# A change to a kernel

A Trainium2 kernel in raw Bass. Each change is traced through the code before it is run; then its result is given, and at the end why.

## The inputs

From the reference program:

~~~python
D_MODEL = 1024
BATCH = 1
SEQ = 256
DEPTH = 2
DEC_BATCH = 8
DEC_SEQ = 4
PAST_LEN = 1024
PAGE_SIZE = 128
N_EVEN = (DEPTH + 1) // 2
N_ODD = DEPTH // 2
A_WIDTH = D_MODEL // 2
A_GROUPS = 8
CHUNK = 128
B_WIDTH = D_MODEL // 2
CONV_W = 31
C_HEADS = 16
KV_GROUPS = 4
HEAD_DIM = D_MODEL // C_HEADS
HPG = C_HEADS // KV_GROUPS
CMP_BLOCK = 32
CMP_STRIDE = 16
CMP_HID = 2 * HEAD_DIM
SEL_BLOCK = 64
N_SEL = 16
WINDOW = 512
WIN_Q_BLOCK = 128
SEL_Q_BLOCK = 32
N_BUCKETS = 32
MAX_DIST = 128
SCALE = HEAD_DIM ** -0.5
D_FF = ((8 * D_MODEL // 3 + 127) // 128) * 128
EPS = 1e-6
NEG = -1e30
FORCE = 1e6
kernel_name = 'hybrid_gmlp_conformer_nsa_step'
~~~

The reference program's inputs, by name, type and shape:

~~~text
x_prompt: float32 [1, 256, 1024]
x_sample: float32 [8, 4, 1024]
c_prompt: float32 [1, 1024]
c_sample: float32 [8, 1024]
cache_cmp_kv: float32 [80, 128, 1, 2, 4, 64]
cache_sel_kv: float32 [80, 128, 1, 2, 4, 64]
page_table: int32 [8, 8]
state_win_kv: float32 [1, 8, 512, 2, 4, 64]
state_conv: float32 [1, 8, 30, 512]
ada_w: float32 [2, 1024, 9216]
ada_b: float32 [2, 9216]
norm_g: float32 [2, 3, 1024]
ffn_w1: float32 [2, 2, 1024, 5632]
ffn_w2: float32 [2, 2, 2816, 1024]
even_w_in: float32 [1, 1024, 2048]
even_w_out: float32 [1, 1024, 1024]
gmlp_v_g: float32 [1, 512]
gmlp_ws: float32 [1, 8, 128, 128]
gmlp_bs: float32 [1, 8, 128]
conv_w: float32 [1, 31, 512]
conv_b: float32 [1, 512]
conv_ln_g: float32 [1, 512]
conv_ln_b: float32 [1, 512]
nsa_w_in: float32 [1, 1024, 2608]
nsa_w_out: float32 [1, 1024, 1024]
q_norm_g: float32 [1, 64]
k_norm_g: float32 [1, 64]
cmp_pe: float32 [1, 2, 32, 64]
cmp_w1: float32 [1, 2, 2048, 128]
cmp_w2: float32 [1, 2, 128, 64]
rel_bias: float32 [32, 16]
~~~

## The kernel

This version passes the check below. Parts that the changes do not touch are left out, as marked.

~~~python
import math
from contextlib import ExitStack
import numpy as np
import concourse.bass as bass
import concourse.mybir as mybir
F32 = mybir.dt.float32
F32R = mybir.dt.float32r
I32 = mybir.dt.int32
ALU = mybir.AluOpType
ACT = mybir.ActivationFunctionType
AX = mybir.AxisListType
P = 128
D = 1024
KD = D // P
NP_, NB, NT = 256, 8, 4
NS = NB * NT
# ... lines 17 to 20 left out
AW = 512
# ... lines 22 to 25 left out
UW = 256
# ... lines 27 to 31 left out
NCMP_S, NCMP_P = 63, 15
# ... lines 33 to 42 left out
ADA_UNITS = 3 * D // UW
# ... lines 44 to 49 left out
C_ID, C_BD, C_UP, C_BLK, C_GRP, C_HALF = 0, 128, 256, 384, 416, 544
C_OH, C_NEW, C_WIN, C_J = 546, 546 + 224, 546 + 224 + 128, 546 + 224 + 132
C_ANTI = C_J + 14
C_COLS = C_ANTI + P
# ... lines 54 to 90 left out
def emit(nc, a, out):
    with ExitStack() as ctx:
        at = [nc.sbuf_base + (-nc.sbuf_base) % 64]
        def sb(name, shape, dt=F32, where=None):
            size = int(np.prod(shape[1:])) * 4
            spot = where if where is not None else at
            h = nc.alloc_sbuf_tensor_at(name, shape, dt, offset=spot[0])
            spot[0] += size + (-size) % 64
            assert spot[0] <= nc.sbuf_usable_end, (name, spot[0])
            return h
        def sem(name):
            return ctx.enter_context(nc.semaphore(name))
        ps = ctx.enter_context(nc.psum_tensor("ps", [P, 8, 512], F32))
        const = sb("const", [P, C_COLS])
# ... lines 105 to 128 left out
        spot = [base]
# ... lines 130 to 133 left out
        spot = [base]
        xin = sb("xin", [P, 3, D], where=spot)
        rows = sb("rows", [P, 5, P], where=spot)
        spot = [base + (KF + 2) * T * 8 + 256]
        wT = sb("wT", [P, 8, P], where=spot)
        wS = sb("wS", [NS, 8, NS], where=spot)
        bsT = sb("bsT", [P, 4, P], where=spot)
        cS = sb("cS", [P, 4, NB, 34], where=spot)
        wsn = sb("wsn", [P, 8, P], where=spot)
        stn = sb("stn", [120, 2, AW], where=spot)
        vns = sb("vns", [NS, AW], where=spot)
        cst = sb("cst", [NS, 2, AW], where=spot)
        spot = [base]
# ... lines 147 to 154 left out
        spot = [base]
# ... lines 156 to 160 left out
        biasc = sb("biasc", [P, 64], where=spot)
        bnew = sb("bnew", [P, 4, NS], where=spot)
        gN = sb("gN", [P, 2, 48], where=spot)
# ... lines 164 to 170 stand in the diff
        assert spot[0] <= base + LATE_AT, spot[0] - base
        spot = [base + LATE_AT]
        gw = sb("gw", [P, KD, 48], where=spot)
# ... lines 174 to 193 left out
        kss = sb("kss", [NCMP_S, 12], where=d_spot)
        e_spot = [reuse]
        KS = [sb(f"KS{i}", [P, 528], where=e_spot) for i in range(2)]
# ... lines 197 to 203 stand in the diff
        kr = [sb(f"kr{i}", [P, 12, 256], where=f_spot) for i in range(2)]
        vr = [sb(f"vr{i}", [P, 12, 256], where=f_spot) for i in range(2)]
        assert f_spot[0] <= nc.sbuf_usable_end
        spot = [ada_at]
        w1c = sb("w1c", [P, 2, 16, P], where=spot)
        spot = [ada_at]
        S = sb("S", [P, 1664], where=spot)
        PTs = sb("PTs", [P, 15, P], where=spot)
        spot = [h_at]
        craw = [sb(f"craw{i}", [P, 4, 2, 256], where=spot) for i in range(2)]
        kcn = sb("kcn", [NCMP_S, 4, 2, HD], where=spot)
        assert spot[0] <= h_at + 8 * KD * T
        spot = [h_at]
        Ur = sb("Ur", [P, 16, 256], where=spot)
        spot = [h_at]
# ... lines 219 to 222 left out
        spot = [tmp_at]
        vcn = sb("vcn", [NCMP_S, NB, 4, HD], where=spot)
        hid = sb("hid", [P, 4, NCMP_S], where=spot)
        mix_landed = sem("mix_landed")
        const_landed, setup_landed = sem("const_landed"), sem("setup_landed")
        credits = sem("credits")
        ones_ready = sem("ones_ready")
        rows_turned = sem("rows_turned")
        vecs_ready = sem("vecs_ready")
        cT_ready = sem("cT_ready")
        x_turned = sem("x_turned")
        x_ready = sem("x_ready")
        raw_landed = [sem(f"raw_landed{s}") for s in range(2)]
        hi_done, lo_done, unit_used = sem("hi_done"), sem("lo_done"), sem("unit_used")
# ... lines 237 to 240 left out
        var_ready, std_ready = sem("var_ready"), sem("std_ready")
# ... lines 242 to 244 left out
        ws_turned, ws_ready, st_turned = sem("ws_turned"), sem("ws_ready"), sem("st_turned")
# ... lines 246 to 265 left out
        group_ready, scored, negmax, exped, scaled, p_turned, pt_ready, pc_ready, o_summed, o_taken = (
            sem(n) for n in ("group_ready", "scored", "negmax", "exped", "scaled", "p_turned", "pt_ready",
# ... lines 268 to 282 left out
        MIX_LANDED = 16 * (4 + NT * NB)
        ident = const[:, C_ID:C_ID + P]
# ... lines 285 to 291 left out
        uses, count = [0, 0], {}
        order = [0] + [x for f in range(4) for x in (ADA_IN_W1[f], ADA_IN_W2[f]) if x is not None]
        previous = [None, None]
        before = {}
        n = 0
        for third in order:
            for u in range(ADA_UNITS):
# ... lines 299 to 301 left out
                count[third, u] = 16 * uses[s]
                before[third, u] = previous[s]
                previous[s] = n
# ... lines 305 to 310 stand in the diff
            eng.sem_inc(passed[name], 1)
        block = ctx.enter_context(nc.Block())
        @block.sync
        def _(sp):
            sp.dma_start(const[:, :], a["consts"]).then_inc(const_landed, 16)
            def send(n, parity, src, k, at_=0):
# ... lines 317 to 326 left out
            def ffn(f):
                base = FFN_BASE[f]
                t1, t2 = ADA_IN_W1[f], ADA_IN_W2[f]
                with sp.Fori(0, HALF_PAIRS) as j:
                    send(base + 2 * j, 0, w1v[f][:, :, bass.ds(j * UW, UW)], KD)
# ... lines 332 to 356 left out
            def odd():
# ... lines 358 to 364 left out
                sp.wait_ge(ada_used, 6 * ADA_UNITS)
# ... lines 366 to 401 left out
        def _(pool):
# ... lines 403 to 491 left out
            pool.memset(ones[:, :], 1.0).then_inc(ones_ready, 1)
            pool.memset(cT[:, :, :], 0.0).then_inc(ones_ready, 1)
            pool.memset(rows[:, :, :], 0.0).then_inc(ones_ready, 1)
            pool.wait_ge(ones_ready, 3)
# ... lines 496 to 502 left out
            pool.dma_start(rows[0:KD, 4, :], a["c_prompt"].rearrange("b (c p) -> (b c) p", p=P)).then_inc(setup_landed, 16)
            pool.dma_start(rows[KD:KD * NC, 4, :], a["c_sample"].rearrange("b (c p) -> (b c) p", p=P)).then_inc(setup_landed, 16)
            pool.dma_start(xin[:, 0:2, :], a["x_prompt"][0].rearrange("(t p) d -> p t d", p=P)).then_inc(setup_landed, 16)
            pool.dma_start(xin[0:NS, 2, :], a["x_sample"].rearrange("b t d -> (b t) d")).then_inc(setup_landed, 16)
            pool.dma_start(wsn[:, :, :], a["gmlp_ws"][0].rearrange("g t s -> t g s")).then_inc(mix_landed, 16)
            for h in range(2):
                src = a["gmlp_bs"][0, h:8:2, :].rearrange("(i g) t -> i g t", i=1).to_broadcast([64, 4, P])
                pool.dma_start(bsT[64 * h:64 * h + 64, :, :], src).then_inc(mix_landed, 16)
            pool.dma_start(stn[:, :, :], a["state_conv"][0].rearrange("(h b) w c -> (b w) h c", h=2)).then_inc(mix_landed, 16)
            pool.dma_start(ptab[:, :], a["page_table"].rearrange("(i b) j -> i (b j)", i=1)).then_inc(table_landed, 16)
            pool.memset(wS[:, :, :], 0.0).then_inc(ones_ready, 1)
            pool.wait_ge(ones_ready, 4)
            with nc.allow_non_contiguous_dma(reason="eight 4 x 4 blocks for each group"):
                for b in range(NB):
                    for t in range(NT):
                        pool.dma_start(wS[NT * b:NT * b + NT, :, NT * b + t],
                                       a["gmlp_ws"][0, :, t, 0:NT].rearrange("g s -> s g")).then_inc(mix_landed, 16)
# ... lines 520 to 539 left out
        def _(act):
            def split(n, parity):
                act.wait_ge(raw_landed[parity], (n - parity) * 8 + 16)
                act.wait_ge(unit_used, n + 1)
                nc.scalar.activation(wH[parity][:, :], raw[parity][:, :], ACT.Copy).then_inc(hi_done, 1)
            def take_ada(third, n):
                act.wait_ge(ada_used, n + 1)
                act.wait_ge(ada_turned, n + 1)
                nc.scalar.activation(mpart[:, :], ps[:, 6, 0:UW], ACT.Copy).then_inc(mpart_ready, 1)
            def ffn(f):
                base = FFN_BASE[f]
                t1, t2 = ADA_IN_W1[f], ADA_IN_W2[f]
                with act.Fori(0, HALF_PAIRS) as j:
# ... lines 553 to 561 left out
                    nc.scalar.activation(hidH[:, bass.ds(2 * j, 2), :], th[:, :, :], ACT.Copy).then_inc(hidhi_done, 1)
# ... lines 563 to 583 left out
            def norm(k):
                act.wait_ge(var_ready, STAT_OF[k] + 1)
                nc.scalar.activation(rowt[:, 1, :], rowt[:, 0, :], ACT.Sqrt).then_inc(std_ready, 1)
                for h in range(2):
                    act.wait_ge(y_ready, 2 * k + h + 1)
                    nc.scalar.activation(hH[:, 4 * h:4 * h + 4, :], tmp[:, 4 * h:4 * h + 4, :], ACT.Copy).then_inc(hhi_done, 1)
            def even():
# ... lines 591 to 603 left out
                act.wait_ge(var_ready, STAT_V + 1)
# ... lines 605 to 608 left out
                for t in range(2):
                    act.wait_ge(v_turned, t + 1)
                    nc.scalar.activation(vn[:, t, :], ps[:, 4 + t, :], ACT.Copy).then_inc(vn_ready, 1)
                act.wait_ge(v_turned, 3)
                nc.scalar.activation(vns[:, :], ps[0:NS, 6, :], ACT.Copy).then_inc(vn_ready, 1)
                act.wait_ge(mix_ready, 1)
                nc.scalar.activation(hH[:, 0:4, :], tmp[:, 0:4, :], ACT.Copy).then_inc(mixhi_done, 1)
                act.wait_ge(glu_turned, 1)
                nc.scalar.activation(cst[0:30, 0, :], ps[0:30, 4, :], ACT.Copy).then_inc(cst_ready, 1)
                nc.scalar.activation(cst[:, 1, :], ps[0:NS, 5, :], ACT.Copy).then_inc(cst_ready, 1)
                act.wait_ge(centred, 1)
                nc.scalar.activation(tmp[:, 4:8, :], acc[:, :, :], ACT.Square).then_inc(csq_done, 1)
                act.wait_ge(var_ready, STAT_LN + 1)
# ... lines 622 to 627 left out
                nc.scalar.activation(hH[:, 4:8, :], tmp[:, 4:8, :], ACT.Copy).then_inc(mixhi_done, 1)
# ... lines 629 to 635 left out
            def odd():
                act.wait_ge(gates_summed, 1)
                nc.scalar.activation(gT[:, :], ps[0:48, 6, 0:T], ACT.Sigmoid).then_inc(gate_ready, 1)
                with act.Fori(0, 5) as i:
                    for u in range(2):
                        act.wait_ge(unit_used, IN1 + 2 * i + u + 3)
                        split(IN1 + 2 * i + u + 2, u)
                        nc.scalar.activation(zT[:, bass.ds(4 * i + 2 * u, 2), :], ps[:, 2 * u:2 * u + 2, 0:T], ACT.Copy).then_inc(z_done, 1)
                for t in range(3):
                    act.wait_ge(kv_turned, t + 1)
                    b = 3 * (t % 2)
                    if t < 2:
                        nc.scalar.activation(kvn[:, t, :], ps[:, b:b + 3, :].rearrange("p b n -> p (b n)"), ACT.Copy).then_inc(kv_rows, 1)
                    else:
                        nc.scalar.activation(kvs[:, :], ps[0:NS, b:b + 3, :].rearrange("p b n -> p (b n)"), ACT.Copy).then_inc(kv_rows, 1)
# ... lines 651 to 661 left out
                nc.scalar.activation(peT[:, :], ps[:, 5, 0:32], ACT.Copy).then_inc(pe_copied, 1)
                act.wait_ge(peb_summed, 1)
                nc.scalar.activation(peb[:, :], ps[:, 5, 32:34], ACT.Copy).then_inc(peb_ready, 1)
                act.wait_ge(bias_summed, 1)
                nc.scalar.activation(bias[:, 0:896], ps[:, 6, 160:161].to_broadcast([P, 896]), ACT.Copy).then_inc(bias_ready, 1)
                nc.scalar.activation(bias[:, 896:1056], ps[:, 6, 0:160], ACT.Copy).then_inc(bias_ready, 1)
                nc.scalar.activation(biasc[:, 0:NCMP_S], ps[:, 6, 161:224], ACT.Copy).then_inc(bias_ready, 1)
                def take_pairs(b, v, done):
                    for n in (0, 2):
                        act.wait_ge(cre_turned, 8 * b + 4 * v + n + 5)
                        act.wait_ge(chid_summed, done)
                        nc.scalar.activation(XTs[v][:, :, P * n:P * n + P], ps[:, n, :].rearrange("p (g q) -> p g q", g=4),
                                             ACT.Copy).then_inc(xta_ready, 1)
# ... lines 675 to 683 left out
                def compressed(s, v, n, V, turned, K, ahead=None):
# ... lines 685 to 692 left out
                    if v == 1:
                        nc.scalar.activation(V, rows_, ACT.Copy).then_inc(ckv_taken, 1)
                    else:
# ... lines 696 to 699 left out
                        nc.scalar.activation(K, ps[:, 6, 0:512 if n == NCMP_P else 256].rearrange("p (g n) -> p g n", n=128)[:, :, 0:n],
                                             ACT.Copy).then_inc(kc_ready, 1)
# ... lines 702 to 705 left out
                with act.Fori(0, NB - 1) as b:
                    step(b, 0, False)
                    step(b, 1, False)
# ... lines 709 to 719 stand in the diff
                                                   accum_out=smallP[:, sl, 1, br:br + 1])
                    ins.then_inc(exped, 1)
                def turned_out(r, G):
# ... lines 723 to 734 stand in the diff
                    nc.scalar.activation(S[:, 1600:1663], S[:, 1600:1663], ACT.Exp, bias=smallS[:, 0:1],
                                         accum_out=smallS[:, 1:2]).then_inc(s_cexp, 1)
                    for b2 in range(2):
# ... lines 738 to 743 left out
                        for k in range(6):
                            act.wait_ge(kt_turned, 12 * i + 6 * b2 + k + 13)
                            nc.scalar.activation(KT[:, k // 3, 512 * (k % 3):512 * (k % 3) + 512], ps[:, 4 + k % 2, :], ACT.Copy).then_inc(kt_ready, 1)
# ... lines 747 to 749 left out
                    for k in range(4):
                        act.wait_ge(s_pturned, 4 * i + k + 1)
                        rows_, n = (P, 4) if k < 3 else (64, 3)
                        if k < 3:
                            nc.scalar.activation(PTs[:, 4 * k:4 * k + 4, :], ps[:, 4 + k % 2, :].rearrange("p (n q) -> p n q", n=4), ACT.Copy).then_inc(s_pready, 1)
                        else:
                            nc.scalar.activation(PTs[0:NS, 12:14, :], ps[0:NS, 5, 0:256].rearrange("p (n q) -> p n q", n=2), ACT.Copy).then_inc(s_pready, 1)
                            nc.scalar.activation(PTs[0:NCMP_S, 14, :], ps[0:NCMP_S, 5, 256:384], ACT.Copy).then_inc(s_pready, 1)
                act.wait_ge(s_done, 4)
                for h in range(2):
                    nc.scalar.activation(hH[:, 4 * h:4 * h + 4, :], zT[:, 4 * h:4 * h + 4, :], ACT.Copy).then_inc(ohi_done, 1)
                out_stage(OUT1, 4)
            def results():
                for t in range(3):
# ... lines 764 to 766 left out
                    nc.scalar.activation(xin[0:n, t, :], ps[0:n, b:b + 2, :].rearrange("p b n -> p (b n)"), ACT.Copy).then_inc(y_rows, 1)
            act.sem_inc(exped, 2)
            act.sem_inc(pt_ready, 2)
# ... lines 770 to 773 left out
            act.wait_ge(ones_ready, 3)
            nc.scalar.activation(cT[:, :, 0:NC], ps[:, 4, 0:KD * NC].rearrange("p (i k) -> p k i", k=KD), ACT.Silu).then_inc(cT_ready, 1)
            for c in range(KD):
                act.wait_ge(x_turned, c + 1)
                nc.scalar.activation(xT[:, c, :], ps[:, c % 4, 0:T], ACT.Copy).then_inc(x_ready, 1)
            act.wait_ge(x_ready, KD)
# ... lines 780 to 799 left out
        def _(dve):
            seen = [0]
            def link(ins):
# ... lines 803 to 815 left out
            def lower(n, parity):
                dve.wait_ge(hi_done, n + 1)
                nc.vector.tensor_tensor(wL[parity][:, :], raw[parity][:, :], wH[parity][:, :].bitcast(F32),
                                        ALU.subtract).then_inc(lo_done, 1)
            def finish_ada(third, u, n, ln):
                dve.wait_ge(ada_turned, n + 2)
                ln(nc.vector.tensor_reduce(msum[:, :, :],
                                           ps[:, 7, 0:256].rearrange("p (c j i) -> p c i j", c=2, j=4)[:, :, 0:NC, :],
                                           AX.X, ALU.add))
                bias = vecA[:, bass.ds(third * 24 + 2 * u, 2)].rearrange("p (c i) -> p c i", i=1).to_broadcast([P, 2, NC])
                dst = adaT[:, third, bass.ds(2 * u, 2), :]
                nc.vector.tensor_tensor(dst, msum[:, :, :], bias, ALU.add).then_inc(ada_done, 1)
            def pair_update(third, q, banks, n_last, ln):
                dve.wait_ge(unit_used, n_last + 3)
                g = adaT[:, third, :, :]
                for t in range(2):
                    x = xT[:, bass.ds(2 * q + t, 1), :]
                    ins = nc.vector.scalar_tensor_tensor(out=x[:, 0, 0:NP_], in0=ps[:, banks + t, 0:NP_],
# ... lines 834 to 840 left out
            def norm(k, ffn_gate):
                l, part = divmod(k, 3)
                A = adaT[:, k, :, :]
                dve.wait_ge(ms_ready, STAT_OF[k] + 1)
                nc.vector.tensor_scalar(rowt[:, 0, :], ps[:, 7, 0:T], 1.0 / D, EPS, ALU.mult, ALU.add).then_inc(var_ready, 1)
                dve.wait_ge(ada_done, ADA_UNITS * (k + 1) + 1)
                g = vecB[:, (3 * l + part) * 8:(3 * l + part) * 8 + 8].rearrange("p (c i) -> p c i", i=1).to_broadcast([P, KD, NC])
                nc.vector.scalar_tensor_tensor(out=gs[:, :, :], in0=A[:, 8:16, :], scalar=1.0, in1=g, op0=ALU.add, op1=ALU.mult)
                if ffn_gate:
                    nc.vector.tensor_scalar(A[:, 16:24, :], A[:, 16:24, :], 0.5, None, ALU.mult)
                dve.wait_ge(std_ready, STAT_OF[k] + 1)
                link(nc.vector.reciprocal(rowt[:, 2, :], rowt[:, 1, :]))
                for h in range(2):
                    c0, c1 = 4 * h, 4 * h + 4
                    y = tmp[:, c0:c1, :]
                    r = rowt[:, 2:3, :].to_broadcast([P, 4, T])
                    link(nc.vector.tensor_tensor(y, xT[:, c0:c1, :], r, ALU.mult))
                    for c in range(c0, c1):
                        nc.vector.tensor_scalar(tmp[:, c, 0:NP_], tmp[:, c, 0:NP_], gs[:, c, 0:1], A[:, c, 0:1],
                                                ALU.mult, ALU.add)
                    ys = y[:, :, NP_:T].rearrange("p c (b t) -> p c b t", t=NT)
                    wide = lambda v: v.rearrange("p c (b t) -> p c b t", t=1).to_broadcast([P, 4, NB, NT])
                    link(nc.vector.tensor_tensor(ys, ys, wide(gs[:, c0:c1, 1:NC]), ALU.mult))
                    nc.vector.tensor_tensor(ys, ys, wide(A[:, c0:c1, 1:NC]), ALU.add).then_inc(y_ready, 1)
                for h in range(2):
                    dve.wait_ge(hhi_done, 2 * k + h + 1)
                    nc.vector.tensor_tensor(hL[:, 4 * h:4 * h + 4, :], tmp[:, 4 * h:4 * h + 4, :],
                                            hH[:, 4 * h:4 * h + 4, :].bitcast(F32), ALU.subtract).then_inc(h_ready, 1)
# ... lines 869 to 911 left out
            def root(r, scale):
                dve.wait_ge(ms_ready, r + 1)
                nc.vector.tensor_scalar(rowt[:, 0, :], ps[:, 7, 0:T], scale, EPS, ALU.mult, ALU.add).then_inc(var_ready, 1)
                dve.wait_ge(std_ready, r + 1)
                link(nc.vector.reciprocal(rowt[:, 2, :], rowt[:, 1, :]))
            def even():
# ... lines 918 to 935 left out
                dve.wait_ge(vecs_ready, 4)
# ... lines 937 to 969 left out
                nc.vector.tensor_tensor(acc[:, :, :], acc[:, :, :], rowt[:, 2:3, :].to_broadcast([P, 4, T]), ALU.subtract).then_inc(centred, 1)
                root(STAT_LN, 1.0 / AW)
                nc.vector.tensor_tensor(acc[:, :, :], acc[:, :, :], rowt[:, 2:3, :].to_broadcast([P, 4, T]), ALU.mult).then_inc(ln_ready, 1)
# ... lines 973 to 982 left out
            def odd():
# ... lines 984 to 991 left out
                for pair in range(4):
                    tok = gcon[:, G_TOK + NS * pair:G_TOK + NS * pair + NS].rearrange("p (i t) -> p i t", i=1).to_broadcast([P, 3, NS])
                    ins = nc.vector.tensor_tensor(gm[:, pair, :, :], ps[:, 6, 128:224].rearrange("p (b t) -> p b t", b=3), tok, ALU.mult)
                link(ins)
                nc.vector.tensor_reduce(gR[:, :, :], gm[:, :, :, :], AX.X, ALU.add).then_inc(gates_ready, 1)
                for m in range(3):
# ... lines 998 to 1005 left out
                    else:
                        for h in range(2):
                            z = zT[:, 12 + 4 * h:14 + 4 * h, :]
                            ins = nc.vector.tensor_tensor(z, z, tmp[:, 4 + 2 * h:6 + 2 * h, :], ALU.mult)
# ... lines 1010 to 1021 left out
                def key_norm(turned, s, n, copies, ln):
# ... lines 1023 to 1028 left out
                    for i in range(copies):
                        dst = kcn[0:n, :, i, :] if copies == 2 else kcn[0:n, 0:2, :, :].rearrange("p a b d -> p (a b) d")
                        ins = nc.vector.tensor_tensor(dst, ps[0:n, 5, 0:256].rearrange("p (g d) -> p g d", g=4), r, ALU.mult)
# ... lines 1032 to 1045 left out
                key_norm(0, 0, NCMP_P, 2, link)
# ... lines 1047 to 1049 left out
                    step(b, 0, False, ln)
                    step(b, 1, False, ln)
                    ln.end()
# ... lines 1053 to 1067 stand in the diff
                    ln(nc.vector.tensor_scalar(f, smallP[:, sl, 1, :], 1e-30, None, ALU.max))
                    ln(nc.vector.reciprocal(f, f))
                    gate = gN[:, t, :].rearrange("p (b h) -> p b h", b=3)[:, :, bass.ds(8 * G + 2 * (r // 4) + r % 2, 1)].rearrange("p b i -> p (b i)")
                    ln(nc.vector.tensor_tensor(f, f, gate, ALU.mult))
                    for br, (c0, c1) in enumerate(((0, ncmp), (16, 16 + nk), (272, 272 + nk))):
                        ins = nc.vector.tensor_scalar(Pp[sl][:, c0:c1], Pp[sl][:, c0:c1], f[:, br:br + 1], None, ALU.mult)
                    ins.then_inc(scaled, 1)
                def turned_out(r, G):
                    t, sl = r // 2 % 2, r % 2
# ... lines 1077 to 1083 stand in the diff
                    dve.wait_ge(o_summed, 16 * G + r + 3)
                    nc.vector.tensor_copy(zT[half, bass.ds(4 * G + 2 * gp + chunk, 1), P * t:P * t + P],
                                          ps[half, 7, 0:P].rearrange("p (i q) -> p i q", i=1)).then_inc(o_taken, 1)
                dve.wait_ge(gates_ready, 1)
# ... lines 1088 to 1096 stand in the diff
                            take(r - 1, G)
                    take(15, G)
                    ln.end()
                col = lambda c, n=1: smallS[:, c:c + n]
                with dve.Fori(0, 4) as i:
# ... lines 1102 to 1107 left out
                    ln(nc.vector.tensor_reduce(col(9), sc, AX.X, ALU.max))
# ... lines 1109 to 1115 left out
                    ln(nc.vector.tensor_reduce(E, quad[:, :, 1:4], AX.X, ALU.add))
# ... lines 1117 to 1172 left out
            dve.sem_inc(pc_ready, 2)
# ... lines 1174 to 1181 left out
            dve.sem_inc(ada_done, 1)
            dve.wait_ge(rows_turned, 5)
            nc.vector.tensor_copy(vecA[:, 0:P], ps[:, 5, 0:P]).then_inc(vecs_ready, 1)
# ... lines 1185 to 1190 stand in the diff
                dve.wait_ge(ws_turned, h + 1)
                up = const[:, C_UP:C_UP + P].rearrange("p (i t) -> p i t", i=1).to_broadcast([P, 4, P])
                nc.vector.tensor_tensor(wT[:, 4 * h:4 * h + 4, :], ps[:, h, :].rearrange("p (g t) -> p g t", g=4), up, ALU.mult).then_inc(ws_ready, 1)
            blk = const[0:NS, C_BLK:C_BLK + NS].rearrange("p (i t) -> p i t", i=1).to_broadcast([NS, 8, NS])
            nc.vector.tensor_tensor(wS[:, :, :], wS[:, :, :], blk, ALU.mult).then_inc(ws_ready, 1)
# ... lines 1196 to 1207 stand in the diff
            norm(2, True)
            ffn(1)
            norm(3, True)
            ffn(2)
            norm(4, False)
            odd()
            norm(5, True)
            ffn(3)
        @block.tensor
        def _(pe):
# ... lines 1218 to 1230 left out
            def ada_unit(third, u, n, landed):
                pe.wait_ge(ada_landed[ada_slot[third, u]], landed)
                pe.wait_ge(mpart_ready, n + 1)
                for i in range(2):
                    for j in range(4):
                        k = 2 * j + i
                        mm = nc.tensor.matmul(ps[32 * j:32 * j + 32, 6, 0:UW], cT[:, k, :], ada[ada_slot[third, u]][:, k, :],
                                              start=(i == 0), stop=(i == 1), skip_group_check=True)
                mm.then_inc(ada_used, 1)
            def turn_ada(n):
                pe.wait_ge(mpart_ready, n + 2)
                pe.wait_ge(ada_done, n + 1)
                for c in range(2):
                    mm = nc.tensor.transpose(ps[:, 7, c * P:c * P + P], mpart[:, c * P:c * P + P], ident)
                mm.then_inc(ada_turned, 1)
            def sum_squares(k):
                pe.wait_ge(sq_done, 4 * (k + 1))
                pe.wait_ge(ada_done, 1 + ADA_UNITS * ADA_BEFORE_NORM[k])
                for c in range(KD):
                    mm = nc.tensor.matmul(ps[:, 7, 0:T], ones[:, :], tmp[:, c, :], start=(c == 0), stop=(c == KD - 1))
                mm.then_inc(ms_ready, 1)
            def ffn(f):
# ... lines 1253 to 1267 left out
                def pair(q, banks):
                    n = base + KF + 4 * q
                    pe.wait_ge(xupd_done, 4 * PAIR_STAGE[f] + q + 1)
                    for u in range(4):
                        pe.wait_ge(hid_done, HALF_PAIRS * (f + 1) + (1 if u == 3 else 0))
                        unit(n + u, u % 2, banks, W2CUT[u], W2CUT[u + 1], hidH, hidL, u == 0, u == 3)
                        if t2 is not None:
                            if u > 0:
                                turn_ada(first_ada[t2] + 3 * q + u - 1)
                            if u < 3:
                                per = 32 if u != 1 else 16
                                ada_unit(t2, u, first_ada[t2] + 3 * q + u, count[t2, u] + per * q)
                if t1 is not None:
                    turn_ada(first_ada[t1] + ADA_UNITS - 1)
# ... lines 1282 to 1284 left out
            def even():
                def project(i):
                    for u in range(2):
                        pe.wait_ge(zin_done, 2 * i + u + 1)
                        unit(IN0 + 2 * i + u, u, 2 * u, 0, KD, hH, hL, True, True)
                pe.wait_ge(h_ready, 4)
                with pe.Fori(0, 2) as i:
                    project(i)
                pe.wait_ge(vsq_done, 1)
                for c in range(4):
                    mm = nc.tensor.matmul(ps[:, 7, 0:T], ones[:, :], tmp[:, c, :], start=(c == 0), stop=(c == 3))
                mm.then_inc(ms_ready, 1)
                with pe.Fori(2, 4) as i:
                    project(i)
                pe.wait_ge(v_ready, 4)
                for t in range(2):
                    for c in range(4):
                        mm = nc.tensor.transpose(ps[:, 4 + t, c * P:c * P + P], vT[:, c, t * P:t * P + P], ident)
                    mm.then_inc(v_turned, 1)
                for c in range(4):
                    mm = nc.tensor.transpose(ps[0:NS, 6, c * P:c * P + P], vT[:, c, NP_:T], ident)
                mm.then_inc(v_turned, 1)
                pe.wait_ge(vn_ready, 3)
                pe.wait_ge(ws_ready, 7)
                pe.wait_ge(glu_ready, 4)
                for c in range(4):
                    for h in range(2):
                        o, ch = ps[64 * h:64 * h + 64, c, :], slice(c * P + 64 * h, c * P + 64 * h + 64)
                        for t in range(2):
                            nc.tensor.matmul(o[:, t * P:t * P + P], vn[:, t, ch], wT[:, 2 * c + h, :], start=True, stop=True)
                        mm = nc.tensor.matmul(o[:, NP_:T], vns[:, ch], wS[:, 2 * c + h, :], start=True, stop=True)
# ... lines 1316 to 1335 left out
            def odd():
                pe.wait_ge(late_landed, 16 * LATE)
                pe.wait_ge(h_ready, 10)
                pe.wait_ge(ada_done, 6 * ADA_UNITS + 1)
# ... lines 1340 to 1371 left out
                nc.tensor.matmul(ps[:, 6, 0:224], TE[:, :], const[:, C_OH:C_OH + 224], start=True, stop=True).then_inc(bias_summed, 1)
                nc.tensor.transpose(ps[:, 5, 0:32], perow[:, :], const[0:32, C_ID:C_ID + 32]).then_inc(pe_turned, 1)
# ... lines 1374 to 1393 left out
                def compress(s, v, n, pairs, turned, keys, copies, ahead=None):
# ... lines 1395 to 1407 left out
                    if v == 0:
# ... lines 1409 to 1414 left out
                        for g in range(4 if copies == 2 else 2):
                            mm = nc.tensor.transpose(ps[:, 6, P * g:P * g + n], flat[:, P * g:P * g + P], const[0:n, C_ID:C_ID + n])
# ... lines 1417 to 1428 left out
                def scores(r, G):
                    gp, chunk, t, sl = r // 8, r // 4 % 2, r // 2 % 2, r % 2
                    nk, ncmp, off = (P, 7, P) if t == 0 else (2 * P, NCMP_P, 0)
# ... lines 1432 to 1440 stand in the diff
                    nc.tensor.matmul(A[:, 0:16 + nk], q, KS[gp][half, 0:16 + nk], start=True, stop=False, skip_group_check=True)
                    nc.tensor.matmul(A[:, 16:16 + nk], anti, rel[:, off:off + nk], start=False, stop=False, skip_group_check=True)
                    c0 = off + 31
                    nc.tensor.matmul(A[:, 0:ncmp], anti, rel[:, c0:c0 + 16 * ncmp - 15:16], start=False, stop=True, skip_group_check=True)
                    nc.tensor.matmul(B[:, 16:16 + nk], q, KS[gp][half, 272:272 + nk], start=True, stop=False, skip_group_check=True)
                    nc.tensor.matmul(B[:, 16:16 + nk], anti, rel[:, off:off + nk], start=False, stop=True, skip_group_check=True).then_inc(scored, 1)
                def turn(r, G):
# ... lines 1448 to 1458 stand in the diff
                    pe.wait_ge(pt_ready, 16 * G + r + 3)
                    pe.wait_ge(pc_ready, 16 * G + r + 3)
                    pe.wait_ge(o_taken, 16 * G + r + 11)
                    o = ps[64 * sl:64 * sl + 64, 7, 0:P]
                    nc.tensor.matmul(o, VC[gp][0:ncmp, :], PC[sl][0:ncmp, :], start=True, stop=False, skip_group_check=True)
                    for br in range(2):
                        for k in range(tiles):
                            c = P * (tiles * br + k)
                            mm = nc.tensor.matmul(o, VS[gp][:, k, br, :], PT[sl][:, c:c + P], start=False,
                                                  stop=(br == 1 and k == tiles - 1), skip_group_check=True)
                    mm.then_inc(o_summed, 1)
# ... lines 1470 to 1478 stand in the diff
                    weigh(15, G)
                with pe.Fori(0, 4) as i:
# ... lines 1481 to 1487 left out
                    nc.tensor.matmul(ps[:, 7, 0:14], const[:, C_GRP:C_GRP + P], smallS[:, 112:126], start=True, stop=True).then_inc(imp_summed, 1)
                    for b2 in range(2):
                        pe.wait_ge(s_kn, 2 * i + b2 + 1)
                        for k in range(6):
                            pe.wait_ge(kt_ready, 12 * i + 6 * b2 + k + 1)
                            G = k // 3
                            for n in range(4):
                                mm = nc.tensor.transpose(ps[:, 4 + k % 2, P * n:P * n + P], kr[b2][:, 4 * (k % 3) + n, P * G:P * G + P], ident)
# ... lines 1496 to 1533 left out
                    nc.tensor.transpose(ps[:, 7, P:2 * P], S[:, 0:P], ident).then_inc(s_oturned, 1)
                pe.wait_ge(o_split, 2)
                out_stage(OUT1, 4)
            pe.sem_inc(p_turned, 2)
# ... lines 1538 to 1544 left out
            pe.wait_ge(const_landed, 16)
            pe.wait_ge(setup_landed, SETUP_LANDED)
            R = lambda n, k: rows[0:n, k, :]
            nc.tensor.transpose(ps[:, 4, 0:KD * NC], rows[0:KD * NC, 4, :], const[0:KD * NC, C_ID:C_ID + KD * NC]).then_inc(rows_turned, 1)
            for k, n, col in ((0, P, 0), (1, 16, P), (2, 64, 256), (3, 4 * CW, 384)):
                nc.tensor.transpose(ps[:, 5, col:col + n], rows[0:n, k, :], const[0:n, C_ID:C_ID + n]).then_inc(rows_turned, 1)
            for c in range(KD):
                if c >= 4:
                    pe.wait_ge(x_ready, c - 3)
# ... lines 1554 to 1559 stand in the diff
                mm = nc.tensor.transpose(ps[:, g // 4, g % 4 * P:g % 4 * P + P], wsn[:, g, :], ident)
                if g % 4 == 3:
                    mm.then_inc(ws_turned, 1)
            for c in range(4):
                if c >= 2:
                    pe.wait_ge(ws_ready, c + 2)
# ... lines 1566 to 1577 stand in the diff
            sum_squares(2)
            ffn(1)
            sum_squares(3)
            ffn(2)
            sum_squares(4)
            odd()
            sum_squares(5)
            ffn(3)
            pe.wait_ge(xupd_done, 26)
            for t in range(3):
# ... lines 1588 to 1590 left out
                for c in range(KD):
                    mm = nc.tensor.transpose(ps[0:n, 2 * (t % 2) + c // 4, c % 4 * P:c % 4 * P + P], xT[:, c, cols], ident)
                mm.then_inc(y_turned, 1)
NORM_OF = [0, 2, 3, 5]
STAT_OF = [0, 1, 4, 5, 6, 7]
# ... lines 1596 to 1614 left out
~~~

## The check

Each version is built for the chip and then run in the instruction-level simulator with its race detector on. The run must end, and the outputs must be finite and agree with the reference within bounds. A version can fail by a data race, a semaphore race, a deadlock, NaN or inf, wrong values, a read of memory that it has not written, or a refusal by the build. The simulator fills memory that was never written with NaN and refuses most reads of bytes that still belong to an earlier tile.

## Change 1, to the kernel above

~~~diff
--- before.py
+++ after.py
@@ -164,7 +164,7 @@
         gR = sb("gR", [P, 4, 3], where=spot)
         KCp = sb("KCp", [P, 4, 16], where=spot)
         vcp = sb("vcp", [NCMP_P, 4, HD], where=spot)
-        smallP = sb("smallP", [P, 2, 3, 3], where=spot)
+        smallP = sb("smallP", [P, 3, 3, 3], where=spot)
         smallS = sb("smallS", [P, 160], where=spot)
         x_spot = [spot[0]]
         kvn = sb("kvn", [P, 2, 12 * P], where=spot)
@@ -197,7 +197,7 @@
         qS = [sb(f"qS{i}", [P, 2, NP_], where=e_spot) for i in range(2)]
         VS = [sb(f"VS{i}", [P, 2, 2, HD], where=e_spot) for i in range(2)]
         VC = [sb(f"VC{i}", [NCMP_P, HD], where=e_spot) for i in range(2)]
-        Pp = [sb(f"Pp{i}", [P, 528], where=e_spot) for i in range(2)]
+        Pp = [sb(f"Pp{i}", [P, 528], where=e_spot) for i in range(3)]
         PT = [sb(f"PT{i}", [P, 512], where=e_spot) for i in range(2)]
         PC = [sb(f"PC{i}", [NCMP_P, P], where=e_spot) for i in range(2)]
         f_spot = [x_spot[0]]
@@ -305,6 +305,9 @@
                 n += 1
         first_ada = {third: ADA_UNITS * k for k, third in enumerate(order)}
         assert [order[k] for k in range(6)] == list(range(6))
+        SCORE_BANKS = (0, 2, 5)
+        def earlier(r):
+            return r if r >= 3 else (2, 1, 1)[r]
         passed = {name: sem(f"passed_{name}") for name in ("sp", "pool", "pe")}
         def hold(eng, name, semaphore, value):
             eng.wait_ge(semaphore, value)
@@ -709,11 +712,11 @@
                 step(NB - 1, 0, True)
                 step(NB - 1, 1, True)
                 def exps(r, G):
-                    t, sl = r // 2 % 2, r % 2
+                    t, sl = r // 2 % 2, r % 3
                     nk, ncmp = (P, 7) if t == 0 else (2 * P, NCMP_P)
                     act.wait_ge(negmax, 16 * G + r + 1)
-                    act.wait_ge(p_turned, 16 * G + r + 1)
-                    b = 2 * sl
+                    act.wait_ge(p_turned, 16 * G + earlier(r))
+                    b = SCORE_BANKS[sl]
                     for br, (dst, src) in enumerate(((Pp[sl][:, 0:ncmp], ps[:, b, 0:ncmp]), (Pp[sl][:, 16:16 + nk], ps[:, b, 16:16 + nk]),
                                                      (Pp[sl][:, 272:272 + nk], ps[:, b + 1, 16:16 + nk]))):
                         ins = nc.scalar.activation(dst, src, ACT.Exp, bias=smallP[:, sl, 0, br:br + 1],
@@ -723,12 +726,13 @@
                     sl, n = r % 2, 256 if r // 2 % 2 == 0 else 512
                     act.wait_ge(p_turned, 16 * G + r + 3)
                     act.wait_ge(o_summed, 16 * G + r + 1)
-                    nc.scalar.activation(PT[sl][:, 0:n], ps[:, 4 + sl, 0:n], ACT.Copy).then_inc(pt_ready, 1)
+                    nc.scalar.activation(PT[sl][:, 0:n], ps[:, 4, 0:n], ACT.Copy).then_inc(pt_ready, 1)
                 with act.Fori(0, 2) as G:
                     exps(0, G)
+                    exps(1, G)
                     for r in range(16):
-                        if r < 15:
-                            exps(r + 1, G)
+                        if r < 14:
+                            exps(r + 2, G)
                         turned_out(r, G)
                 with act.Fori(0, 4) as i:
                     act.wait_ge(s_cmax, i + 1)
@@ -1053,15 +1057,15 @@
                 step(NB - 1, 0, True, link)
                 step(NB - 1, 1, True, link)
                 def maxima(r, G, ln):
-                    t, sl = r // 2 % 2, r % 2
+                    t, sl = r // 2 % 2, r % 3
                     nk, ncmp = (P, 7) if t == 0 else (2 * P, NCMP_P)
                     dve.wait_ge(scored, 16 * G + r + 1)
                     mx = smallP[:, sl, 2, :]
-                    nc.vector.tensor_reduce(mx[:, 0:1], ps[:, 2 * sl, 0:ncmp], AX.X, ALU.max)
-                    ln(nc.vector.tensor_reduce(mx[:, 1:3], ps[:, 2 * sl:2 * sl + 2, 16:16 + nk], AX.X, ALU.max))
+                    nc.vector.tensor_reduce(mx[:, 0:1], ps[:, SCORE_BANKS[sl], 0:ncmp], AX.X, ALU.max)
+                    ln(nc.vector.tensor_reduce(mx[:, 1:3], ps[:, SCORE_BANKS[sl]:SCORE_BANKS[sl] + 2, 16:16 + nk], AX.X, ALU.max))
                     nc.vector.tensor_scalar(smallP[:, sl, 0, :], mx, -1e20, -1.0, ALU.max, ALU.mult).then_inc(negmax, 1)
                 def scale(r, G, ln):
-                    t, sl = r // 2 % 2, r % 2
+                    t, sl = r // 2 % 2, r % 3
                     nk, ncmp = (P, 7) if t == 0 else (2 * P, NCMP_P)
                     dve.wait_ge(exped, 16 * G + r + 3)
                     f = smallP[:, sl, 2, :]
@@ -1077,7 +1081,7 @@
                     ncmp = 7 if t == 0 else NCMP_P
                     dve.wait_ge(p_turned, 16 * G + r + 3)
                     dve.wait_ge(o_summed, 16 * G + r + 1)
-                    nc.vector.tensor_copy(PC[sl][0:ncmp, :], ps[0:ncmp, 2 * sl + 1, 384:512]).then_inc(pc_ready, 1)
+                    nc.vector.tensor_copy(PC[sl][0:ncmp, :], ps[0:ncmp, SCORE_BANKS[r % 3] + 1, 384:512]).then_inc(pc_ready, 1)
                 def take(r, G):
                     gp, chunk, t = r // 8, r // 4 % 2, r // 2 % 2
                     half = slice(64 * (r % 2), 64 * (r % 2) + 64)
@@ -1088,9 +1092,10 @@
                 with dve.Fori(0, 2) as G:
                     ln = Links(G, 16 * 4, 2)
                     maxima(0, G, ln)
+                    maxima(1, G, ln)
                     for r in range(16):
-                        if r < 15:
-                            maxima(r + 1, G, ln)
+                        if r < 14:
+                            maxima(r + 2, G, ln)
                         scale(r, G, ln)
                         turned_out(r, G)
                         if r > 0:
@@ -1185,6 +1190,12 @@
             nc.vector.tensor_copy(vecA[:, P:144], ps[:, 5, P:P + 16]).then_inc(vecs_ready, 1)
             nc.vector.tensor_copy(vecB[:, :], ps[:, 5, 256:256 + 64]).then_inc(vecs_ready, 1)
             nc.vector.tensor_copy(vecC[:, :], ps[:, 5, 384:384 + 4 * CW]).then_inc(vecs_ready, 1)
+            dve.wait_ge(vecs_ready, 4)
+            for u in range(ADA_UNITS):
+                finish_ada(0, u, u, link)
+            lower(0, 0)
+            lower(1, 1)
+            norm(0, True)
             dve.wait_ge(mix_landed, MIX_LANDED)
             dve.wait_ge(const_landed, 16)
             for h in range(2):
@@ -1196,12 +1207,6 @@
             for c in range(4):
                 dve.wait_ge(st_turned, c + 1)
                 nc.vector.tensor_copy(cS[:, c, :, 0:30], ps[:, 2 + c % 2, 0:240].rearrange("p (b w) -> p b w", w=30)).then_inc(ws_ready, 1)
-            dve.wait_ge(vecs_ready, 4)
-            for u in range(ADA_UNITS):
-                finish_ada(0, u, u, link)
-            lower(0, 0)
-            lower(1, 1)
-            norm(0, True)
             ffn(0)
             norm(1, False)
             even()
@@ -1432,9 +1437,9 @@
                     half = slice(64 * sl, 64 * sl + 64)
                     if r % 8 == 0:
                         pe.wait_ge(group_ready, 16 * G + 8 * gp + 8)
-                    pe.wait_ge(exped, 16 * G + r + 1)
-                    pe.wait_ge(pc_ready, 16 * G + r + 1)
-                    A, B = ps[:, 2 * sl, :], ps[:, 2 * sl + 1, :]
+                    pe.wait_ge(exped, 16 * G + earlier(r))
+                    pe.wait_ge(pc_ready, 16 * G + earlier(r))
+                    A, B = ps[:, SCORE_BANKS[r % 3], :], ps[:, SCORE_BANKS[r % 3] + 1, :]
                     q = qS[gp][half, chunk, P * t:P * t + P]
                     anti = const[:, C_ANTI:C_ANTI + P]
                     rel = Ur[:, bass.ds(8 * G + 2 * (r // 4) + r % 2, 1), :].rearrange("p i n -> p (i n)")
@@ -1448,11 +1453,10 @@
                     t, sl = r // 2 % 2, r % 2
                     ncmp = 7 if t == 0 else NCMP_P
                     pe.wait_ge(scaled, 16 * G + r + 1)
-                    pe.wait_ge(pt_ready, 16 * G + r + 1)
-                    pe.wait_ge(pc_ready, 16 * G + r + 1)
+                    pe.wait_ge(pt_ready, 16 * G + r + 2)
                     for k, c in enumerate((16, 272) if t == 0 else (16, 144, 272, 400)):
-                        nc.tensor.transpose(ps[:, 4 + sl, P * k:P * k + P], Pp[sl][:, c:c + P], ident)
-                    nc.tensor.transpose(ps[0:ncmp, 2 * sl + 1, 384:512], Pp[sl][:, 0:ncmp], ident).then_inc(p_turned, 1)
+                        nc.tensor.transpose(ps[:, 4, P * k:P * k + P], Pp[r % 3][:, c:c + P], ident)
+                    nc.tensor.transpose(ps[0:ncmp, SCORE_BANKS[r % 3] + 1, 384:512], Pp[r % 3][:, 0:ncmp], ident).then_inc(p_turned, 1)
                 def weigh(r, G):
                     gp, t, sl = r // 8, r // 2 % 2, r % 2
                     ncmp, tiles = (7, 1) if t == 0 else (NCMP_P, 2)
@@ -1470,9 +1474,10 @@
                 pe.wait_ge(u_landed, 16)
                 with pe.Fori(0, 2) as G:
                     scores(0, G)
+                    scores(1, G)
                     for r in range(16):
-                        if r < 15:
-                            scores(r + 1, G)
+                        if r < 14:
+                            scores(r + 2, G)
                         turn(r, G)
                         if r > 0:
                             weigh(r - 1, G)
@@ -1554,6 +1559,12 @@
                 for t in range(2):
                     nc.tensor.transpose(ps[:, c % 4, t * P:t * P + P], xin[:, t, c * P:c * P + P], ident)
                 nc.tensor.transpose(ps[:, c % 4, NP_:T], xin[0:NS, 2, c * P:c * P + P], const[0:NS, C_ID:C_ID + NS]).then_inc(x_turned, 1)
+            pe.wait_ge(ones_ready, 3)
+            pe.wait_ge(cT_ready, 1)
+            for u in range(ADA_UNITS):
+                ada_unit(0, u, u, count[0, u])
+                turn_ada(u)
+            sum_squares(0)
             pe.wait_ge(mix_landed, MIX_LANDED)
             pe.wait_ge(x_ready, KD)
             for g in range(8):
@@ -1566,12 +1577,6 @@
                 for h in range(2):
                     mm = nc.tensor.transpose(ps[:, 2 + c % 2, 120 * h:120 * h + 120], stn[:, h, c * P:c * P + P], const[0:120, C_ID:C_ID + 120])
                 mm.then_inc(st_turned, 1)
-            pe.wait_ge(ones_ready, 3)
-            pe.wait_ge(cT_ready, 1)
-            for u in range(ADA_UNITS):
-                ada_unit(0, u, u, count[0, u])
-                turn_ada(u)
-            sum_squares(0)
             ffn(0)
             sum_squares(1)
             even()
~~~

### Trace

1. Hunks in order.
 - `smallP` goes from 2 to 3 slots.
 - `Pp` goes from 2 to 3 buffers.
 - `SCORE_BANKS = (0, 2, 5)` and `earlier(r)` are new.
 - ACT: `exps` uses slot r % 3 and a `p_turned` wait through `earlier`. `turned_out` reads bank 4 only. The loop runs two tiles ahead.
 - DVE: `maxima`, `scale` and `turned_out` use slot r % 3 and the new banks. The loop runs two tiles ahead.
 - DVE start: the `finish_ada` loop, both `lower` calls and `norm(0, True)` move ahead of the `wT`, `wS` and `cS` work.
 - PE: `scores` and `turn` take the new banks and waits, and the loop runs two tiles ahead.
 - PE start: the ada units and `sum_squares(0)` move ahead of the `wsn` and `stn` transposes.

2. Space. `smallP` was 72 bytes and becomes 108; both round to 128, so later offsets stay. `Pp` adds 528*4 = 2112 bytes, already a multiple of 64. The start of `e_spot` is left out, so no total can be formed; the growth is small.

3. Does `earlier(r)` free the right slot? `exped`, `p_turned` and `pc_ready` each start with credit 2, so tile i (global) leaves the count at i+3.
 - r = 3, G = 0: slot 0 was used by tile 0, count 3; `earlier(3)` = 3.
 - r = 8: tile 5 gives 8, matching.
 - r = 15: tile 12 gives 15, matching.
 - G = 1: r = 0 takes slot 0, last used by tile 15 (15 % 3 = 0), count 18 = 16+2. r = 1 takes slot 1, last used by tile 13, count 16; the wait is 17. r = 2 takes slot 2, last used by tile 14, count 17; the wait is 17.
 - G = 0, r = 0, 1, 2 wait for 2, 1, 1, all met by the credit.
 The table holds for `A`, `B`, `Pp` and the `accum_out` column of `smallP`.

4. Is bank 4 alone enough for the transposed P? `turn(r)` waits `pt_ready` at 16G+r+2, which is tile r-1 copied out by ACT. For r = 0 of G = 1 that is 18, tile 15. This closes on that line. The column range 384:512 of bank B is reused by tile r+3, which waits `pc_ready` at r+3; tile r brings exactly that count.

5. Can the deeper loop deadlock? At trip r:
 - PE issues `scores(r+2)` (needs exped and pc_ready of tile r-1), `turn(r)`, `weigh(r-1)`.
 - ACT issues `exps(r+2)` (needs p_turned of tile r-1), then `turned_out(r)`.
 - DVE issues `maxima(r+2)`, `scale(r)`, `turned_out(r)`, `take(r-1)`.
 At r = 0: scores 0, 1, 2 pass on credit, maxima 0, 1, 2 follow, exps 0, 1, 2 follow, `scale(0)` sees exped 3, and `turn(0)` sees scaled 1. At r = 7: `scores(9)` needs tile 6's PC copy, which needs `turn(6)` and `weigh(4)`, both issued already. At r = 15 no scores are issued; `weigh(15)` ends the trip. No cycle appears.

6. Links. `Links(G, 16 * 4, 2)` still counts one link per `maxima` and three per `scale`, so 64 per trip. The total is unchanged.

7. Who last used banks 5 and 6 before `scores(2)`? Previously PE first wrote bank 5 in `turn(1)`, behind `scaled`, hence behind ACT's and DVE's work. Now `scores(2)` writes banks 5 and 6 on credit, right after the compressed steps, where `key_norm` reads bank 5 and ACT reads bank 6 into `K`. Only `group_ready` and `u_landed` stand between; their producers and any `ckv_taken` wait on PE are left out. This place stays open.

8. The moved start block on PE. The new order is: x transposes, ada units in banks 6 and 7, `sum_squares(0)` in bank 7, then `wsn` into banks 0 and 1, `stn` into banks 2 and 3, then `ffn(0)`. The `wsn` transposes keep `pe.wait_ge(x_ready, KD)`, so ACT has emptied banks 0 to 3. Deadlock: DVE serves `finish_ada` in the same new order, and ACT has no printed part in `wT` or `cS`; none is seen.

9. Question: what orders `ffn(0)`'s PSUM writes after DVE's last reads of banks 2 and 3? DVE's `ws_ready` counts are 1 and 2 (`wT`), 3 (`wS`), 4 to 7 (`cS`, c = 0 to 3). PE for c = 2 waits `ws_ready` 4, so c = 0 is copied out. For c = 3 it waits 5, so c = 1 is copied out. After the transpose c = 3 the copies c = 2 (bank 2) and c = 3 (bank 3) may both be pending. The next printed PE wait on these copies is `pe.wait_ge(ws_ready, 7)` in `even()`, after `ffn(0)`.

10. In the earlier version the order came from the removed sequence: DVE ran `finish_ada`, `lower` and `norm(0, True)` after the `cS` copies, so `ada_done`, `lo_done` and `h_ready`, which PE needs before its first unit, implied the copies had finished. Now all of these are raised before the copies. `lower(0, 0)` and `lower(1, 1)` raise `lo_done` by 2, both halves of `norm(0)` raise `h_ready`, and `ada_done` stands at 1 + 12 = 13, which also meets `turn_ada(12)`. Units 0 and 1 of `ffn(0)` therefore have their operands while DVE may still be at `cS`.

11. Which banks do units 0 and 1 write? The printed projections use `unit(IN0 + 2 * i + u, u, 2 * u, ...)` for banks 2u and 2u+1, and `odd()` reads `ps[:, 2 * u:2 * u + 2, 0:T]`. Ada holds 6 and 7. The `ffn` first-half lines are left out; the same pairs would put unit 1 into banks 2 and 3, columns 0:T, over `ps[:, 2 + c % 2, 0:240]` that DVE is reading. A bank-free wait there would count consumption of earlier units and start on credit, so on trip one it would not cover `cS`. The Trainium skill's PSUM page says a TensorE write and a VectorE access on one bank and quadrant must be ordered by a semaphore; the hardware does not arbitrate.

12. SBUF of the moved code: `norm(0)` writes `tmp`, `gs` and `hL`; `wT`, `wS` and `cS` lie at `base + (KF + 2) * T * 8 + 256`. No new overlap is visible. `wsn` and `stn` still wait for `mix_landed` on PE.

13. Weighing. The three-slot ring closes by count. The reordered start drops the DVE-to-PE order that protected the last `cS` reads of banks 2 and 3, and no printed wait replaces it. The bank 5/6 entry of `scores(2)` is a second, weaker place of the same kind. The forecast is an unordered PSUM access, first at the entry of `ffn(0)`, with the left-out `ffn` lines as the remaining doubt.

Verdict before the run: it fails with a data race (chance of passing: 23 in 100).

### Result

The version failed with a data race.

~~~text
PsumBankConflict: PSUM bank conflict (core 0): PE WRITE(ps) and the earlier DVE READ(ps) both use PSUM bank 2, partitions 0-31, and nothing orders them: the earlier instruction is DVE instruction #56 and engine PE is only synchronized with DVE instructions through #55.
Prior Instruction I-3234 : DVE TensorCopy wait:S[st_turned]>=3 out=[dt.float32@cS_83_set+544:[[1088, 128], [34, 8], [1, 30]]] in=[dt.float32@ps_set+1024:[[4096, 128], [1, 240]]]  update:S[ws_ready]++1
Current Instruction I-6211 :  PE Matmult wait:S[lo_done]>=R[PE_tmp_6208] out=[dt.float32@ps_set+1024:[[4096, 128], [1, 288]]] in=[dt.float32r@hH_63_set:[[2304, 128], [1, 288]], dt.float32r@wL1_70_set:[[2048, 128], [1, 128]]] start_tensor_calc=True stop_tensor_calc=False tile_size=(128, 128) tile_position=(0, 0) 
~~~

## Trying a fix

Steps 9 to 11 found it: DVE #56 is the `cS` copy for c = 2, which reads bank 2, and nothing orders PE's `lo_done` matmul, which writes there, after it. PE needs `ws_ready` 7 before `ffn(0)`. Step 7's open entry gets tile 0's `exped`, count 3, before `scores(2)`.

~~~diff
--- before.py
+++ after.py
@@ -1438,5 +1438,5 @@
                     if r % 8 == 0:
                         pe.wait_ge(group_ready, 16 * G + 8 * gp + 8)
-                    pe.wait_ge(exped, 16 * G + earlier(r))
+                    pe.wait_ge(exped, 16 * G + (3 if r == 2 else earlier(r)))
                     pe.wait_ge(pc_ready, 16 * G + earlier(r))
                     A, B = ps[:, SCORE_BANKS[r % 3], :], ps[:, SCORE_BANKS[r % 3] + 1, :]
@@ -1578,4 +1578,5 @@
                     mm = nc.tensor.transpose(ps[:, 2 + c % 2, 120 * h:120 * h + 120], stn[:, h, c * P:c * P + P], const[0:120, C_ID:C_ID + 120])
                 mm.then_inc(st_turned, 1)
+            pe.wait_ge(ws_ready, 7)
             ffn(0)
             sum_squares(1)
~~~

Count 7 covers two `wT`, one `wS` and four `cS` writes, all fed by transposes issued before the wait, so no cycle forms. Count 3 of `exped` puts `scores(2)` behind ACT's earlier reads and, through `negmax`, DVE's; tile 0 does not need tile 2. The left-out `e_spot` total and start lines could still hide a second fault, but the printed counts close, so a pass is likelier than not. Chance of passing: 82 in 100.

The patched version passed the check.

The pass confirms that `pe.wait_ge(ws_ready, 7)` closes the reported race; the patched version was not run on a chip. It cures the fault but adds more order than the message asks for. The `exped` edit guessed at left-out lines and was not tested alone. In the first trip of `G` it gives up starting `scores(2)` on credit; in the second it replaces the wait for count 17, the previous trip's tile 14, by one for count 19, that trip's own tile 0. The first wait holds all of `ffn(0)`; before its unit 1 would be the narrower place, if unit 0 keeps off banks 2 and 3, which the left-out `ffn` lines would have to show. The try said that all seven writes are fed by transposes. The `wS` write is not: its input comes by DMA, and DVE waits for `mix_landed` first. That wait does not depend on the new one either, so the absence of a cycle stands.

## Why change 1 failed

The rule that decides the case is on the Trainium skill's PSUM page: accesses by two engines to one bank and quadrant need a semaphore between them, because the hardware does not arbitrate. Before the change DVE's program order protected these lines, since `lower(0, 0)`, `lower(1, 1)` and `norm(0, True)` stood after the copies. An overlap on a chip would raise a collision and give wrong data; how often it would occur was not measured.

The trace in hindsight. The forecast of a data race at the entry of `ffn(0)` was right, and steps 9 to 11 decided it. The ring counts of steps 3 to 6 recompute.

Step 11 inferred the bank of the `ffn` unit from `even()` and `odd()`, since the `ffn` lines are left out; the message settles it for bank 2, and bank 3 stays inferred. Its remark on a bank-free wait starting on credit stayed a guess. Step 7's doubt about banks 5 and 6 also rests on left-out lines. The patched version orders that place, so its pass does not show whether the order was missing there.

To carry over. When a block of one engine's work moves ahead of its PSUM copies, list the semaphores raised inside that block that another engine used as proof the copies were finished, and count which copies the remaining waits still cover before that engine's next write to the bank.
